# A change to a kernel

A Trainium2 kernel in Tile for eight cores. Each change is traced through the code before it is run; then its result is given, and at the end why.

## The inputs

From the reference program:

~~~python
D_MODEL = 1024
BATCH = 1
SEQ = 1024
DEPTH = 1
GRID_W = 64
CTX_LEN = 256
N_DIR = 2
N_BRANCH = 2
EPS = 1e-6
LRU_WIDTH = 1024
LRU_HEADS = 16
LRU_HEAD_DIM = LRU_WIDTH // LRU_HEADS
LRU_CONV = 4
LRU_C = 8.0
SSD_INNER = 2 * D_MODEL
SSD_HEAD_DIM = 64
SSD_HEADS = SSD_INNER // SSD_HEAD_DIM
SSD_GROUPS = 4
SSD_STATE = 128
SSD_CONV = 4
SSD_CHUNK = 128
SSD_CONV_DIM = SSD_INNER + 2 * SSD_GROUPS * SSD_STATE
FFN_DIM = 2816
FFN_CONV = 3
IN_SIZES = (LRU_WIDTH, LRU_WIDTH, SSD_INNER, SSD_CONV_DIM, N_DIR * SSD_HEADS, N_BRANCH * D_MODEL)
IN_DIM = 2 * LRU_WIDTH + SSD_INNER + SSD_CONV_DIM + N_DIR * SSD_HEADS + N_BRANCH * D_MODEL
kernel_name = "hybrid_rglru_ssd_convffn_dit"
~~~

The reference program's inputs, by name, type and shape, before any split over the cores:

~~~text
x: bfloat16 [1, 1024, 1024]
c: bfloat16 [1, 1024]
ctx: bfloat16 [1, 256, 1024]
c_ctx: bfloat16 [1024]
ada_w: bfloat16 [1, 1024, 6144]
ada_b: bfloat16 [1, 6144]
norm_mix_w: bfloat16 [1, 1024]
norm_ffn_w: bfloat16 [1, 1024]
w_in: bfloat16 [1, 1024, 9280]
lru_conv_w: bfloat16 [1, 4, 1024]
lru_conv_b: bfloat16 [1, 1024]
lru_wa: bfloat16 [1, 2, 16, 64, 64]
lru_ba: bfloat16 [1, 2, 1024]
lru_wx: bfloat16 [1, 2, 16, 64, 64]
lru_bx: bfloat16 [1, 2, 1024]
lru_lambda: bfloat16 [1, 2, 1024]
lru_proj: bfloat16 [1, 1024, 1024]
ssd_conv_w: bfloat16 [1, 4, 3072]
ssd_conv_b: bfloat16 [1, 3072]
ssd_dt_bias: bfloat16 [1, 2, 32]
ssd_a_log: bfloat16 [1, 2, 32]
ssd_d: bfloat16 [1, 32]
ssd_norm_w: bfloat16 [1, 2048]
ssd_proj: bfloat16 [1, 2048, 1024]
w_out: bfloat16 [1, 1024, 1024]
ffn_w_up: bfloat16 [1, 1024, 5632]
ffn_conv_w: bfloat16 [1, 3, 3, 2816]
ffn_conv_b: bfloat16 [1, 2816]
ffn_w_down: bfloat16 [1, 2816, 1024]
final_norm_w: bfloat16 [1024]
~~~

## The kernel

This version passes the check below. Parts that the changes do not touch are left out, as marked.

~~~python
import concourse.bass as bass
from concourse import mybir
from concourse.replica_groups import PhysicalAddress, get_dma_mask_from_physical, logical_to_physical_core_id
F32 = mybir.dt.float32
BF = mybir.dt.bfloat16
AF = mybir.ActivationFunctionType
OP = mybir.AluOpType
EPS = 1e-6
ALL = ("core_a", "core_b", "hbm")
GROUPS = [list(range(8))]
def input_shard_spec():
    return {
        "ada_w": (None, None, ALL),
        "ada_b": (None, ALL),
        "lru_conv_w": (None, None, ALL),
        "lru_conv_b": (None, ALL),
        "lru_wa": (None, None, ALL, None, None),
        "lru_ba": (None, None, ALL),
        "lru_wx": (None, None, ALL, None, None),
        "lru_bx": (None, None, ALL),
        "lru_lambda": (None, None, ALL),
        "ssd_dt_bias": (None, None, ALL),
# ... lines 23 to 27 left out
def kernel(tc, ins, outs):
    nc = tc.nc
    V, S, G, T, D = nc.vector, nc.scalar, nc.gpsimd, nc.tensor, nc.sync
    out = outs[0]
    pid = D.partition_id()
    const = tc.alloc_tile_pool(name="const", bufs=1)
    psp = tc.alloc_tile_pool(name="ps", bufs=8, space=bass.MemoryType.PSUM)
    def bank(shape, dt=F32, nm="bank"):
        return psp.tile(shape, dt, name=nm, tag="bank")
    def ct(shape, dt, nm, pool=None):
        return (pool or const).tile(shape, dt, name=nm, tag=nm)
    def memset(eng, ap, v):
        eng.memset(ap, v)
    w_ssdproj = const.tile([128, 16, 1024], BF, name="w_ssdproj", tag="w32")
    xown = ct([128, 1024], BF, "xown")
    fw_row = ct([128, 1024], BF, "fw_row")
    hpool = tc.alloc_tile_pool(name="hpool", bufs=1, side="right")
    hT = ct([128, 8, 1280], BF, "hT", hpool)
    NW = 1288
    W = ct([128, 8, NW], BF, "W", hpool)
    front = tc.alloc_tile_pool(name="front", bufs=1)
# ... lines 49 to 51 left out
    D.dma_start(out=pa[0:8, :], in_=ins["c"][0, :].rearrange("(k p) -> k p", p=128))
    S.dma_start(out=pa[8:16, :], in_=ins["c_ctx"][:].rearrange("(k p) -> k p", p=128))
    D.dma_start(out=pa[16:22, :], in_=ins["ada_b"][0, :].rearrange("(k p) -> k p", p=128))
    S.dma_start(out=pa[22:30, :], in_=ins["norm_mix_w"][0, :].rearrange("(k p) -> k p", p=128))
    for kk in range(0, 8, 4):
        D.dma_start(out=ada[:, kk:kk + 4, :], in_=ins["ada_w"][0, kk * 128:(kk + 4) * 128, :].rearrange("(k p) c -> p k c", p=128))
    xst = []
    PT = [2, 3, 4, 5, 6, 7, 8, 9, 0, 1]
    for i in (1, 2, 3, 4, 0):
        xt = front.tile([128, 2, 1024], BF, name="xst", tag="xst", bufs=5)
        src = ins["ctx"][0] if i == 0 else ins["x"][0, (i - 1) * 256:i * 256, :]
        S.dma_start(out=xt[:], in_=src.rearrange("(i p) c -> p i c", p=128))
        xst += [xt[:, 0, :], xt[:, 1, :]]
    ZX, ZB = 4096, 6144
    g4 = pid // 2
    CXS, CB, CC, CLX, CZ, CLG, CGT, CDT = 0, 256, 384, 512, 640, 896, 1024, 1280
    w_in = ins["w_in"]
    def ldw(c0, off, n):
        D.dma_start(out=W[:, :, c0:c0 + n], in_=w_in[0, :, bass.ds(off, n)].rearrange("(k p) c -> p k c", p=128))
    ident = ct([128, 128], BF, "ident")
    V.memset(ident[:], 0.0)
    G.affine_select(out=ident[:], in_=ident[:], compare_op=OP.not_equal, fill=1.0, base=0, pattern=[[-1, 128]], channel_multiplier=1)
    ones32 = ct([128, 128], F32, "ones32")
    V.memset(ones32[:], 1.0)
    U32 = ct([128, 128], F32, "U32")
    G.affine_select(out=U32[:], in_=ones32[:], compare_op=OP.is_ge, fill=0.0, base=0, pattern=[[1, 128]], channel_multiplier=-1)
    L32 = ct([128, 128], F32, "L32")
    G.affine_select(out=L32[:], in_=ones32[:], compare_op=OP.is_ge, fill=0.0, base=0, pattern=[[-1, 128]], channel_multiplier=1)
    NEG = -1e30
    mask = ct([128, 2, 4, 128], BF, "mask")
    V.memset(mask[:], 0.0)
    G.affine_select(out=mask[:, 0], in_=mask[:, 0], compare_op=OP.is_ge, fill=NEG, base=0, pattern=[[0, 4], [1, 128]], channel_multiplier=-1)
    G.affine_select(out=mask[:, 1], in_=mask[:, 1], compare_op=OP.is_ge, fill=NEG, base=0, pattern=[[0, 4], [-1, 128]], channel_multiplier=1)
    selm = ct([128, 2, 8], F32, "selm")
    V.memset(selm[:], 0.0)
    for q in range(2):
        for sp in range(3):
            G.affine_select(out=selm[:, q], in_=selm[:, q], compare_op=OP.not_equal, fill=1.0, base=-8 * sp - 32 * q, pattern=[[-1, 8]], channel_multiplier=1)
    onesr = ct([128, 128], BF, "onesr")
    V.memset(onesr[:], 0.0)
# ... lines 92 to 96 left out
    def rsqrt_mean(dst, ssq, n, tmp):
        G.tensor_scalar(tmp, ssq, 1.0 / n, EPS, OP.mult, OP.add)
        G.tensor_tensor(dst, tmp, nhalf[:, 0:ssq.shape[1]], OP.pow)
    ET = mybir.EngineType
# ... lines 101 to 111 left out
    pa_ps = bank([128, 32], BF)
    T.transpose(pa_ps[:], pa[:], ident[0:32, 0:32])
    V.tensor_copy(paT[:], pa_ps[:])
    S.activation(sth[:], paT[:, 0:16], AF.Tanh, scale=0.5)
    V.tensor_scalar(sth[:], sth[:], 0.5, 0.5, OP.mult, OP.add)
    V.tensor_tensor(scT[:].rearrange("p k s -> p s k"), sth[:].rearrange("p (s k) -> p s k", s=2), paT[:, 0:16].rearrange("p (s k) -> p s k", s=2), OP.mult)
    def sumsq(i, eng=None):
        if eng is V:
            junk = front.tile([128, 1024], BF, name="junkV", bufs=1)
            V.scalar_tensor_tensor(junk[:], xst[i], 1.0, xst[i], OP.mult, OP.mult, accum_out=ssq[:, i:i + 1])
            return
        junk = front.tile([128, 1024], BF, name="junkA", bufs=1)
        S.activation(junk[:], xst[i], AF.Square, accum_out=ssq[:, i:i + 1])
    xns, tps = {}, {}
    def rs(i):
        rsqrt_mean(rstd[:, i:i + 2], ssq[:, i:i + 2], 1024.0, rtmp[:, i:i + 2])
    def xn(j, eng):
        xns[j] = front.tile([128, 1024], BF, name="xn", bufs=4)
        if eng is G:
            G.tensor_scalar(xns[j][:], xst[j], rstd[:, j:j + 1], 1.0, OP.mult, OP.mult)
        else:
            V.tensor_scalar(xns[j][:], xst[j], rstd[:, j:j + 1], None, OP.mult)
    def xtrans(j):
        tps[j] = bank([128, 8, 128], BF)
        for k in range(8):
            T.transpose(tps[j][:, k, :], xns[j][:, k * 128:(k + 1) * 128], ident[:])
    def xevac(j, eng):
        dst = hT[:, :, PT[j] * 128:(PT[j] + 1) * 128]
        if eng is S:
            S.copy(dst, tps[j][:])
        else:
            V.tensor_copy(dst, tps[j][:])
    AB = ct([128, 4, 8], F32, "AB")
    mg = ct([128, 2, 8], F32, "mg")
    def modx(half):
        sl = slice(256 + half * 512, 768 + half * 512)
        for k in range(8):
            V.tensor_scalar(hT[:, k, sl], hT[:, k, sl], AB[:, 0, k:k + 1], AB[:, 2, k:k + 1], OP.mult, OP.add)
    gt = ct([128, 8, 256], BF, "gt", hpool)
    xr = ct([128, 80], F32, "xr")
    v4 = lambda t: t[:].rearrange("p (d i h) -> p d i h", d=2, i=10)
    gts, gfs = {}, {}
    def gt_mm(i):
        gts[i] = bank([128, 264])
        for k in range(8):
            T.matmul(gts[i][:], hT[:, k, i * 128:(i + 1) * 128], W[:, k, CGT:CGT + 264], start=(k == 0), stop=(k == 7))
    def gt_act(i):
        gfs[i] = hpool.tile([128, 256], F32, name="gf", bufs=2)
        S.activation(gfs[i][:], gts[i][:, 0:256], AF.Tanh, scale=0.5)
    def gt_dve(i):
        V.tensor_scalar(gt[:, i - 2, :], gfs[i][:], 0.5, 0.5, OP.mult, OP.add)
        V.tensor_tensor(v4(xr)[:, :, i, :], gts[i][:, 256:264].rearrange("p (d h) -> p d h", d=2), dtb[:].rearrange("p (d h) -> p d h", d=2), OP.add)
# ... lines 164 to 171 left out
    with tc.collective(replica_groups=GROUPS, shared_outs=[mods[:]], sems=1) as cc:
# ... lines 173 to 180 left out
        dtb = ct([128, 8], BF, "dtb")
        alog = ct([128, 8], BF, "alog")
        D.dma_start(out=dtb[:], in_=ins["ssd_dt_bias"][0].rearrange("a b -> (a b)").partition_broadcast(128))
        D.dma_start(out=alog[:], in_=ins["ssd_a_log"][0].rearrange("a b -> (a b)").partition_broadcast(128))
# ... lines 185 to 188 left out
        NPB = 96
# ... lines 190 to 192 left out
        def ldrow(src, n):
            r = len(rows)
            rows.extend([0] * n)
            D.dma_start(out=pb[r:r + n, 0:src.shape[-1]], in_=src)
            return r
        scw = ins["ssd_conv_w"]
        scb = ins["ssd_conv_b"]
        R_LCW = ldrow(ins["lru_conv_w"][0], 4)
        R_XCW = ldrow(scw[0, :, bass.ds(pid * 256, 128)], 4)
# ... lines 202 to 204 left out
        R_LCB = ldrow(ins["lru_conv_b"][0:1, :], 1)
        R_BCB = ldrow(scb[0:1, bass.ds(g4 * 128 + 2048, 128)], 1)
        R_CCB = ldrow(scb[0:1, bass.ds(g4 * 128 + 2560, 128)], 1)
        R_BA = ldrow(ins["lru_ba"][0], 2)
        R_BX = ldrow(ins["lru_bx"][0], 2)
        R_LAM = ldrow(ins["lru_lambda"][0], 2)
        R_SNW = ldrow(ins["ssd_norm_w"][0, :].rearrange("(k p) -> k p", p=128), 16)
        R_NFW = ldrow(ins["norm_ffn_w"][0, :].rearrange("(k p) -> k p", p=128), 8)
        fcw = ins["ffn_conv_w"][0].rearrange("a b c -> (a b) c")
        R_FCW = ldrow(fcw[:, 0:128], 9)
        ldrow(fcw[:, 128:256], 9)
        ldrow(fcw[:, 256:352], 9)
        R_FCB = ldrow(ins["ffn_conv_b"][0:1, 0:128], 1)
# ... lines 218 to 221 left out
        D.dma_start(out=dsk[:], in_=ins["ssd_d"][0].partition_broadcast(128))
        brow = ct([128, 384], BF, "brow")
        V.memset(brow[:], 0.0)
        D.dma_start(out=brow[0:1, 0:256], in_=scb[0:1, bass.ds(pid * 256, 256)])
        D.dma_start(out=brow[0:1, 256:384], in_=scb[0:1, bass.ds(g4 * 128 + 2048, 128)])
# ... lines 227 to 233 left out
        D.dma_start(out=w_ssdproj[:], in_=ins["ssd_proj"][0].rearrange("(k p) c -> p k c", p=128))
        D.dma_start(out=xown[:], in_=ins["x"][0, bass.ds(pid * 128, 128), :])
        D.dma_start(out=fw_row[:], in_=ins["final_norm_w"][:].partition_broadcast(128))
# ... lines 237 to 252 left out
        xevac(1, V)
        cc.wait_inc(cc.sems[0], inc, acquire=[mods[:]])
    xevac(3, S)
    xevac(2, V)
# ... lines 257 to 294 left out
    for k in range(8):
        S.activation(hT[:, k, 0:256], hT[:, k, 0:256], AF.Identity, scale=AB[:, 1, k:k + 1], bias=AB[:, 3, k:k + 1])
    for i in (6, 7, 8, 9):
        gt_mm(i)
        gt_act(i)
        gt_dve(i)
    dt_ps = bank([128, 2, 8])
    for i in range(2):
        for k in range(8):
            T.matmul(dt_ps[:, i, :], hT[:, k, i * 128:(i + 1) * 128], W[:, k, CDT:CDT + 8], start=(k == 0), stop=(k == 7))
        V.tensor_tensor(v4(xr)[:, :, i, :], dt_ps[:, i, :].rearrange("p (d h) -> p d h", d=2), dtb[:].rearrange("p (d h) -> p d h", d=2), OP.add)
    nega = ct([128, 8], F32, "nega")
    front_order.__exit__(None, None, None)
    grow = ct([128, 2, 1024], BF, "grow")
    AB2 = ct([128, 2, 8], F32, "AB2")
    gtA = ct([128, 8, 256], BF, "gtA")
    ylA = ct([128, 8, 128], BF, "ylA")
    gA = ct([128, 8, 2, 128], BF, "gA")
    def a2a(dst, src, pattern):
        with tc.collective(replica_groups=GROUPS, shared_outs=[dst], sems=1) as cc:
            inc = cc.remote_dma_broadcast_einops(dst, src, remote_sem=cc.sems[0], rearrange=pattern)
            cc.wait_inc(cc.sems[0], inc, acquire=[dst])
    front.release()
    mix = tc.alloc_tile_pool(name="mix", bufs=1, reuse_waits="tile")
    wk = tc.alloc_tile_pool(name="wk", bufs=2, reuse_waits="tile")
    pe_order = tc.manual_schedule(engines={ET.PE, ET.Activation})
    pe_order.__enter__()
    sm = lambda nm, dt=F32, n=80: ct([128, n], dt, nm, mix)
    a2a(gtA[:], gt[:], "R p S f -> S p R f")
    pb_ps = bank([128, NPB], BF)
    T.transpose(pb_ps[:], pb[:], ident[0:NPB, 0:NPB])
    pbT = ct([128, NPB], F32, "pbT")
    V.tensor_copy(pbT[:], pb_ps[:])
    for q, base in ((0, 16), (1, 40)):
        gb_ = wk.tile([128, 8, 128], BF, name="gbc")
        G.tensor_copy(gb_[:], mg[:, q, :].unsqueeze(2).to_broadcast([128, 8, 128]))
        for half in range(2):
            ps = bank([128, 512])
            for k in range(4):
                T.matmul(ps[:, k * 128:(k + 1) * 128], gb_[:, half * 4 + k, :], ident[:], start=True, stop=True)
            S.copy(grow[:, q, half * 512:(half + 1) * 512], ps[:])
    SEG = [(0, 256, 2), (256, 512, 262), (768, 512, 774)]
    xp = ct([128, 5, 1288], BF, "xp", mix)
    for c0 in (0, 258):
        G.memset(xp[:, :, c0:c0 + (2 if c0 == 0 else 4)], 0.0)
    G.memset(xp[:, :, 1286:1288], 0.0)
    def proj1(col, si, seg, fn):
        t0, n, dst = seg
        ps = bank([128, 512])
        for k in range(8):
            T.matmul(ps[:, 0:n], W[:, k, col:col + 128], hT[:, k, t0:t0 + n], start=(k == 0), stop=(k == 7))
        fn(si, ps, n, dst)
    def proj(m, col, on, segs=None):
        for si, seg in enumerate(segs or SEG):
            proj1(col, si, seg, lambda si, ps, n, dst: on(xp[:, m, dst:dst + n], ps[:, 0:n]))
    glg = ct([128, 1024], BF, "glg", mix)
    def lgproj(half):
        proj1(CLG, half, SEG[1 + half], lambda si, ps, n, dst: S.activation(glg[:, si * 512:(si + 1) * 512], ps[:], AF.Gelu_apprx_tanh))
    proj(4, CLX, V.tensor_copy, SEG[1:2])
    proj(4, CLX, S.copy, SEG[2:3])
    proj(4, CLX, V.tensor_copy, SEG[0:1])
    ax, el, dtt, da = sm("ax"), sm("el"), sm("dtt"), sm("da")
    S.activation(nega[:], alog[:], AF.Exp)
    S.activation(ax[:], xr[:], AF.Abs)
    S.activation(el[:], ax[:], AF.Exp, scale=-1.0)
    lsa = ct([128, 2], F32, "lsa")
    lsb = ct([128, 2], F32, "lsb")
    c4 = ct([128, 2], F32, "c4")
    S.activation(lsa[:], pbT[:, R_LAM:R_LAM + 2], AF.Abs)
    S.activation(lsa[:], lsa[:], AF.Exp, scale=-1.0)
    S.activation(el[:], el[:], AF.Ln, bias=1.0)
    S.activation(lsa[:], lsa[:], AF.Ln, bias=1.0)
    V.scalar_tensor_tensor(dtt[:], xr[:], 0.0, el[:], OP.max, OP.add)
    for d in range(2):
        V.scalar_tensor_tensor(v4(da)[:, d], v4(dtt)[:, d], -1.0, nega[:, d * 4:(d + 1) * 4].unsqueeze(1).to_broadcast([128, 10, 4]), OP.mult, OP.mult)
    ldt = sm("ldt")
    V.tensor_scalar(ldt[:], dtt[:], 1e-18, None, OP.max)
    S.activation(ldt[:], ldt[:], AF.Ln)
    NDG = 20
    diag = ct([128, NDG, 128], BF, "diag", mix)
    for i in range(NDG):
        V.tensor_scalar(diag[:, i, :], ident[:], pbT[:, R_LCW + i:R_LCW + i + 1], None, OP.mult)
    V.tensor_scalar(lsb[:], pbT[:, R_LAM:R_LAM + 2], 0.0, 4.0, OP.min, OP.mult)
    V.scalar_tensor_tensor(c4[:], lsa[:], -4.0, lsb[:], OP.mult, OP.add)
    hb = ct([128, 4], F32, "hb")
    V.tensor_scalar(hb[:], pbT[:, R_BA:R_BA + 4], 0.5, None, OP.mult)
    V.scalar_tensor_tensor(AB2[:, 0, :], m48[:, 32:40, 0], 1.0, pbT[:, R_NFW:R_NFW + 8], OP.add, OP.mult)
    V.tensor_copy(AB2[:, 1, :], m48[:, 24:32, 0])
    for half in range(2):
        lgproj(half)
    u = ct([128, 1280], BF, "u", mix)
    for t0, n, dst in SEG:
        ps = bank([128, 512])
        for j in range(4):
            T.matmul(ps[:, 0:n], diag[:, j, :], xp[:, 4, dst + j - 2:dst + j - 2 + n], start=(j == 0), stop=(j == 3))
        V.tensor_scalar(u[:, t0:t0 + n], ps[:, 0:n], pbT[:, R_LCB:R_LCB + 1], None, OP.add)
    proj(2, CB, V.tensor_copy, SEG[0:1])
    hh = ct([128, 2, 1280], BF, "hh", mix)
    avs, ths, tis = [], [], []
    for d in range(2):
        tr = mix.tile([128, 1280], F32, name="tr")
        ti = mix.tile([128, 1280], BF, name="ti%d" % d)
        for t0, n, dst in SEG:
            ps = bank([128, 512])
            T.matmul(ps[:, 0:n], wg[:, d, 0, :], u[:, t0:t0 + n], start=True, stop=True)
            S.activation(tr[:, t0:t0 + n], ps[:, 0:n], AF.Tanh, scale=0.5, bias=hb[:, d:d + 1])
            ps = bank([128, 512])
            T.matmul(ps[:, 0:n], wg[:, d, 1, :], u[:, t0:t0 + n], start=True, stop=True)
            S.activation(ti[:, t0:t0 + n], ps[:, 0:n], AF.Tanh, scale=0.5, bias=hb[:, 2 + d:3 + d])
        av = ct([128, 1280], F32, "av%d" % d, mix)
        th = ct([128, 1280], BF, "th%d" % d, mix)
        S.activation(av[:], tr[:], AF.Exp, scale=c4[:, d:d + 1], bias=c4[:, d:d + 1])
        S.activation(th[:], tr[:], AF.Tanh, scale=c4[:, d:d + 1], bias=c4[:, d:d + 1])
        sq = mix.tile([128, 1280], BF, name="sq")
        (G if d == 0 else V).tensor_tensor(sq[:], av[:], av[:], OP.mult)
        V.scalar_tensor_tensor(th[:], sq[:], 1.0, th[:], OP.add, OP.mult)
        V.tensor_scalar(th[:], th[:], -0.25, 0.0, OP.mult, OP.max)
        V.scalar_tensor_tensor(ti[:], ti[:], 1.0, u[:], OP.add, OP.mult)
        avs.append(av)
        ths.append(th)
        tis.append(ti)
        if d == 0:
            proj(2, CB, V.tensor_copy, SEG[1:])
            proj(0, CXS, V.tensor_copy, SEG[0:1])
            cs_ps = bank([128, 160])
            T.matmul(cs_ps[:, 0:40], U32[:], da[:, 0:40], start=True, stop=True)
            T.matmul(cs_ps[:, 40:80], L32[:], da[:, 40:80], start=True, stop=True)
            T.matmul(cs_ps[:, 80:160], ones32[:], da[:], start=True, stop=True)
            cs, tot, wst, etot, lmc = sm("cs"), sm("tot"), sm("wst"), sm("etot"), sm("lmc")
            V.tensor_copy(cs[:], cs_ps[:, 0:80])
            S.activation(etot[:], cs_ps[:, 80:160], AF.Exp)
            V.tensor_tensor(tot[:], cs_ps[:, 80:160], cs[:], OP.subtract)
            S.activation(wst[:], tot[:], AF.Exp)
            V.tensor_tensor(wst[:], wst[:], dtt[:], OP.mult)
            V.tensor_tensor(lmc[:], ldt[:], cs[:], OP.subtract)
            ecs = sm("ecs")
            S.activation(ecs[:], cs_ps[:, 0:80], AF.Exp)
            spl = ct([128, 8, 24], BF, "spl", mix)
            spm = ct([128, 8, 56], BF, "spm", mix)
            G.memset(spm[:], 0.0)
            G.memset(spm[:, :, 0:24], 1.0)
            for q, src in enumerate((cs, lmc)):
                rv = src[:].rearrange("p (d i h) -> p d i h", d=2, i=10)[:, :, 2:10, :]
                for sp in range(3):
                    sv = (spl[:, :, sp * 8:(sp + 1) * 8] if q == 0 else spm[:, :, 32 + sp * 8:40 + sp * 8]).rearrange("p c (d h) -> p d c h", d=2)
                    for dd in range(2):
                        V.tensor_copy(sv[:, dd], rv[:, dd])
                        if sp < 2:
                            V.tensor_tensor(rv[:, dd], rv[:, dd], sv[:, dd], OP.subtract)
            csT = ct([128, 1024], BF, "csT", mix)
            lmT = ct([128, 1024], BF, "lmT", mix)
            G.memset(csT[:], 0.0)
            G.memset(lmT[:], 0.0)
    proj(0, CXS, V.tensor_copy, SEG[1:])
    proj(1, CXS + 128, V.tensor_copy)
    for d in range(2):
        av, ti, iu = avs[d], tis[d], ths[d]
        bq = mix.tile([128, 1280], BF, name="bq", tag="sq")
        S.activation(bq[:], ths[d][:], AF.Sqrt)
        V.tensor_tensor(iu[:], ti[:], bq[:], OP.mult)
        if d == 0:
            V.tensor_tensor_scan(hh[:, 0, :], av[:], iu[:], 0.0, OP.mult, OP.add)
        else:
            V.tensor_tensor_scan(hh[:, 1, 0:256][:, ::-1], av[:, 0:256][:, ::-1], iu[:, 0:256][:, ::-1], 0.0, OP.mult, OP.add)
            V.tensor_tensor_scan(hh[:, 1, 256:1280][:, ::-1], av[:, 256:1280][:, ::-1], iu[:, 256:1280][:, ::-1], hh[:, 1, 0:1], OP.mult, OP.add)
    for n, src, dst in ((24, spl, csT), (56, spm, lmT)):
        tq = bank([n, 1024], BF)
        for c in range(8):
            T.transpose(tq[:, c * 128:(c + 1) * 128], src[:, c, :], ident[:])
        V.tensor_copy(dst[0:n, :], tq[:])
    BT = ct([128, 2, 1024], BF, "BT", mix)
    def btq(q, half):
        ps = bank([128, 512])
        base = 262 + half * 512
        for j in range(4):
            T.matmul(ps[:], diag[:, 4 + (2 + q) * 4 + j, :], xp[:, 2 + q, base + j - 2:base + j + 510], start=(j == 0), stop=(j == 3))
        rb = (R_BCB, R_CCB)[q]
        S.activation(BT[:, q, half * 512:(half + 1) * 512], ps[:], AF.Silu, bias=pbT[:, rb:rb + 1])
    btq(0, 0)
    btq(0, 1)
    xB = ct([128, 10, 384], BF, "xB", mix)
    for i in range(10):
        base = 2 + i * 128 if i < 2 else 262 + (i - 2) * 128
        nm = 3 if i < 2 else 2
        ps = bank([128, 384])
        T.matmul(ps[:, 0:nm * 128], onesr[:], brow[:, 0:nm * 128], start=True, stop=False, skip_group_check=True)
        for m in range(nm):
            for j in range(4):
                T.matmul(ps[:, m * 128:(m + 1) * 128], xp[:, m, base + j - 2:base + j + 126], diag[:, 4 + m * 4 + j, :], start=False, stop=(j == 3), skip_group_check=True)
        S.activation(xB[:, i, 0:nm * 128], ps[:, 0:nm * 128], AF.Silu)
        if i == 2:
# ... lines 486 to 490 left out
    yl = mix.tile([128, 1024], BF, name="yl", tag="u")
# ... lines 492 to 497 left out
    prev = [mix.tile([128, 8, 256], BF, name="prev%d" % d, tag=("tr", "av0")[d]) for d in range(2)]
# ... lines 499 to 501 left out
    def state_step(n):
        for d in range(2):
# ... lines 504 to 508 left out
            xw = wk.tile([128, 4, 64], BF, name="xw%d" % d, bufs=3)
# ... lines 510 to 512 left out
            new = wk.tile([128, 256], F32, name="st%d" % d)
# ... lines 514 to 519 left out
    zs = mix.tile([128, 2, 1024], BF, name="zs")
    cbs = mix.tile([128, 8, 128], BF, name="cbs", tag="ti1")
    def cbh(half):
        ps = bank([128, 4, 128])
        for c in range(4):
            cc_ = half * 4 + c
            T.matmul(ps[:, c, :], BT[:, 0, cc_ * 128:(cc_ + 1) * 128], BT[:, 1, cc_ * 128:(cc_ + 1) * 128], start=True, stop=True)
        V.tensor_copy(cbs[:, half * 4:(half + 1) * 4, :], ps[:])
    def zproj(t, half):
        proj1(CZ + t * 128, half, SEG[1 + half], lambda si, ps, n, dst: S.activation(zs[:, t, si * 512:(si + 1) * 512], ps[:], AF.Silu))
# ... lines 530 to 533 left out
    MC = {}
    RB = {}
    av1b = []
    def rows_of(dh):
        if dh < 4:
            t = mix.tile([128, 1024], BF, name="rb%d" % dh, tag=("ti0", "sq", "th0", "th1")[dh])
            RB[dh] = t[:]
        elif dh < 6:
            if dh == 4:
                av1b.append(mix.tile([128, 2, 1024], BF, name="rb45", tag="av1"))
            RB[dh] = av1b[0][:, dh - 4, :]
        else:
            RB[dh] = XE[:, dh - 2, :]
        G.tensor_scalar(RB[dh], csT[:], selm[:, 0, dh:dh + 1], selm[:, 1, dh:dh + 1], OP.mult, OP.add)
    EV = lambda c: XE[:, c // 2, (c % 2) * 512:(c % 2 + 1) * 512]
    def offs(c):
        ps = bank([128, 512])
        for d in range(2):
            T.matmul(ps[:, d * 256:(d + 1) * 256], BT[:, 1, c * 128:(c + 1) * 128], prev[d][:, c, :], start=True, stop=True)
        e4 = EV(c).rearrange("p (d h q) -> p d h q", d=2, h=4)
        V.tensor_tensor(e4, ps[:].rearrange("p (d h q) -> p d h q", d=2, h=4), v4(ecs)[:, :, 2 + c, :].unsqueeze(3).to_broadcast([128, 2, 4, 64]), OP.mult)
    def ssd_args(b):
        half, pr = blocks[b]
        for hq in range(2):
            h = pr * 2 + hq
            es = []
            for d in range(2):
                dh = d * 4 + h
                ps = bank([128, 512])
                T.matmul(ps[:], ident[:], mask[:, d].rearrange("p c l -> p (c l)"), start=True, stop=False, skip_group_check=True)
                for c in range(4):
                    cs_ = slice((half * 4 + c) * 128, (half * 4 + c + 1) * 128)
                    T.matmul(ps[:, c * 128:(c + 1) * 128], lmT[:, cs_], RB[dh][:, cs_], start=False, stop=(c == 3), skip_group_check=True)
                e = wk.tile([128, 512], BF, name="e%d" % d)
                S.activation(e[:], ps[:], AF.Exp)
                es.append(e)
            mt = wk.tile([128, 4, 128], BF, name="mt%d" % hq)
            mf = mt[:].rearrange("p c l -> p (c l)")
            V.tensor_tensor(mf, es[0][:], es[1][:], OP.add)
            V.tensor_tensor(mf, mf, cbs[:, half * 4:(half + 1) * 4, :].rearrange("p c l -> p (c l)"), OP.mult)
            MC[b, hq] = mt
    def ssd_y(b):
        half, pr = blocks[b]
        yp = bank([128, 4, 128])
        for c in range(4):
            for d in range(2):
                T.matmul(yp[:, c, :], EV(half * 4 + c)[:, d * 256 + pr * 128:d * 256 + (pr + 1) * 128], ident[:], start=(c == 0 and d == 0), stop=False, skip_group_check=True)
        for c in range(4):
            for hq in range(2):
                hc = (pr * 2 + hq) * 64
                T.matmul(yp[hq * 64:(hq + 1) * 64, c, :], xB[:, 2 + half * 4 + c, hc:hc + 64], MC[b, hq][:, c, :], start=False, stop=False, skip_group_check=True)
                T.matmul(yp[hq * 64:(hq + 1) * 64, c, :], xB[:, 2 + half * 4 + c, hc:hc + 64], dI[:, pr * 2 + hq, :], start=False, stop=True, skip_group_check=True)
        V.tensor_tensor(gg[:, pr, half * 512:(half + 1) * 512], yp[:].rearrange("p c l -> p (c l)"), zs[:, pr, half * 512:(half + 1) * 512], OP.mult)
    fill = [lambda: btq(1, 0), lambda: btq(1, 1), lambda: cbh(0), lambda: zproj(0, 0), lambda: cbh(1), lambda: zproj(1, 0), lambda: zproj(0, 1), lambda: None, lambda: zproj(1, 1), lambda: None]
    XE = None
    for n in range(10):
        state_step(n)
        fill[n]()
        if n == 1:
            XE = mix.tile([128, 6, 1024], BF, name="XE", tag="xp")
# ... lines 594 to 603 left out
    r1 = tc.alloc_tile_pool(name="r1", bufs=1, side="right", reuse_waits="tile")
    w_lruproj = r1.tile([128, 8, 1024], BF, name="w_lruproj", tag="w16")
    w_out = ct([128, 8, 1024], BF, "w_outt", r1)
    D.dma_start(out=w_lruproj[:], in_=ins["lru_proj"][0].rearrange("(k p) c -> p k c", p=128))
    D.dma_start(out=w_out[:], in_=ins["w_out"][0].rearrange("(k p) c -> p k c", p=128))
# ... lines 609 to 624 left out
    late = tc.alloc_tile_pool(name="late", bufs=1)
    w_up = ct([128, 8, 704], BF, "w_up", late)
    D.dma_start(out=w_up[:, :, 0:352], in_=ins["ffn_w_up"][0, :, bass.ds(pid * 352, 352)].rearrange("(k p) c -> p k c", p=128))
    D.dma_start(out=w_up[:, :, 352:704], in_=ins["ffn_w_up"][0, :, bass.ds(pid * 352 + 2816, 352)].rearrange("(k p) c -> p k c", p=128))
# ... lines 629 to 636 left out
    hsl = lambda half: slice(half * 512, (half + 1) * 512)
# ... lines 638 to 641 left out
    for half in range(2):
        ps = bank([128, 512])
# ... lines 644 to 653 left out
    def merge(half):
        hs = hsl(half)
        V.tensor_tensor(acc[:, hs].rearrange("p (r f) -> p r f", r=4), acc[:, hs].rearrange("p (r f) -> p r f", r=4), gtA[:, half * 4:(half + 1) * 4, 128:256], OP.mult)
        V.tensor_tensor(mb[:, hs], acc[:, hs], mm[:, hs], OP.add)
    def transpose4(q, src):
        tp = bank([128, 4, 128], BF)
        for k in range(4):
            kk = q * 4 + k
            T.transpose(tp[:, k, :], src[:, kk * 128:(kk + 1) * 128], ident[:])
        return tp
    for half in range(2):
        hs = hsl(half)
        for g in range(4):
# ... lines 667 to 676 left out
            if half == 0 and g == 0:
                ps0 = ps
                continue
            if half == 0 and g == 1:
                S.activation(acc[:, hs], ps0[:], AF.Copy, scale=grs[:, 0:1])
            if g == 0:
                S.activation(acc[:, hs], ps[:], AF.Copy, scale=grs[:, 0:1])
            else:
                V.scalar_tensor_tensor(acc[:, hs], ps[:], grs[:, g:g + 1], acc[:, hs], OP.mult, OP.add)
        if half == 0:
            merge(0)
    w_dnA = const.tile([128, 8, 2, 1024], BF, name="w_dnA", tag="w32")
    w_dnB = r1.tile([128, 8, 1024], BF, name="w_dnB", tag="w16")
    wd = ins["ffn_w_down"][0].rearrange("(r q) c -> r q c", q=352)
    D.dma_start(out=w_dnB[0:96, :, :], in_=wd[:, 256:352, :].rearrange("r p c -> p r c"))
    xps = [bank([128, 512]) for half in range(2)]
    tp0 = transpose4(0, mb)
    S.copy(mT[:, 0:4, :], tp0[:])
    merge(1)
    for half in range(2):
        T.matmul(xps[half][:], ident[:], xown[:, hsl(half)], start=True, stop=False, skip_group_check=True)
    for k in range(4):
        for half in range(2):
            T.matmul(xps[half][:], mT[:, k, :], w_out[:, k, hsl(half)], start=False, stop=False, skip_group_check=True)
    tp1 = transpose4(1, mb)
    S.copy(mT[:, 4:8, :], tp1[:])
    for c0, c1 in ((0, 512), (512, 768), (768, 1024)):
        half = c0 // 512
        for k in range(4, 8):
            T.matmul(xps[half][:, c0 - half * 512:c1 - half * 512], mT[:, k, :], w_out[:, k, c0:c1], start=False, stop=(k == 7), skip_group_check=True)
    jk = ct([128, 2, 512], BF, "jk", late)
    x1h = ct([128, 1024], BF, "x1h", late)
    x1f = ct([128, 1024], F32, "x1f", late)
    h2 = [ct([128, 4, 128], BF, "h2%d" % q, late) for q in range(2)]
    h2A = [ct([128, 8, 4, 128], BF, "h2A%d" % q, late) for q in range(2)]
    b2 = ct([128, 8], BF, "b2", late)
    ubias = ct([128, 6], F32, "ubias", late)
    rdiag = ct([128, 128], BF, "rdiag", late)
    s1 = ct([128, 3], F32, "n1s", late)
    s2 = ct([128, 1], F32, "n1t", late)
    n1 = ct([128, 1], F32, "n1r", late)
    V.tensor_copy(b2[:], AB2[:, 1, :])
    jf = jk[:].rearrange("p a b -> p (a b)")
    for i, (c0, c1) in enumerate(((0, 512), (512, 768), (768, 1024))):
        half = c0 // 512
        pv = xps[half][:, c0 - half * 512:c1 - half * 512]
        S.activation(jf[:, c0:c1], pv, AF.Square, scale=1.0 / 32.0, accum_out=s1[:, i:i + 1])
        V.tensor_copy(x1h[:, c0:c1], pv)
        if i == 1:
            V.scalar_tensor_tensor(s1[:, 0:1], s1[:, 0:1], EPS, s1[:, 1:2], OP.add, OP.add)
    MS = (128, 128, 96)
    ub_ps = bank([128, 6])
    for uv in range(2):
        for m in range(3):
            c0 = uv * 352 + m * 128
            for k in range(8):
                T.matmul(ub_ps[0:MS[m], uv * 3 + m:uv * 3 + m + 1], w_up[:, k, c0:c0 + MS[m]], b2[:, k:k + 1], start=(k == 0), stop=(k == 7))
    with tc.collective(replica_groups=GROUPS, shared_outs=[h2A[0][:], h2A[1][:]], sems=2) as cc:
        incs = []
        V.tensor_tensor(s2[:], s1[:, 0:1], s1[:, 2:3], OP.add)
        G.tensor_tensor(n1[:], s2[:], nhalf[:, 0:1], OP.pow)
        V.tensor_scalar(rdiag[:], ident[:], n1[:], None, OP.mult)
        for q in range(2):
            tp = bank([128, 4, 128])
            for k in range(4):
                kk = q * 4 + k
                T.matmul(tp[:, k, :], x1h[:, kk * 128:(kk + 1) * 128], rdiag[:], start=True, stop=True)
            if q == 0:
                S.copy(h2[q][:], tp[:])
            else:
                V.tensor_copy(h2[q][:], tp[:])
            incs.append(cc.remote_dma_broadcast_einops(h2A[q][:], h2[q][:], remote_sem=cc.sems[q], repeat="R p k f -> S p R k f"))
        warm = bank([128, 512])
        for k in range(13):
            T.matmul(warm[:], ident[:], x1h[:, 0:512], start=True, stop=True)
        V.tensor_copy(ubias[:, 0:2], ub_ps[:, 0:2])
        V.tensor_copy(ubias[:, 3:5], ub_ps[:, 3:5])
        V.tensor_copy(ubias[0:96, 2:3], ub_ps[0:96, 2:3])
        V.tensor_copy(ubias[0:96, 5:6], ub_ps[0:96, 5:6])
        for k in range(8):
            V.tensor_scalar(w_up[:, k, :], w_up[:, k, :], AB2[:, 0, k:k + 1], None, OP.mult)
        for half in range(2):
            S.copy(x1f[:, hsl(half)], xps[half][:])
        for q in range(2):
            cc.wait_inc(cc.sems[q], incs[q], acquire=[h2A[q][:]])
    G.memset(w_dnA[0:1, 0, 0, 0:2], 0.0)
    for t in range(2):
        D.dma_start(out=w_dnA[:, :, t, :], in_=wd[:, t * 128:t * 128 + 128, :].rearrange("r p c -> p r c"))
    fdiag = ct([128, 9, 128], BF, "fdiag", r1)
    for i in range(9):
        V.tensor_scalar(fdiag[:, i, :], ident[:], pbT[:, R_FCW + 9 + i:R_FCW + 10 + i], None, OP.mult)
    vv = ct([128, 3, 1024], BF, "vv", late)
    glu = [ct([128, 1024], BF, "glu%d" % m, late) for m in range(3)]
    gluA = [ct([128, 8, 128], BF, "gluA%d" % m, late) for m in range(3)]
    ug = ct([128, 2, 512], BF, "ug", late)
    G.memset(glu[2][96:128, :], 0.0)
    def up_mm(ps, m, uv, half, ks):
        M = MS[m]
        c0 = uv * 352 + m * 128
        for k in ks:
            T.matmul(ps[0:M, :], w_up[:, k, c0:c0 + M], h2A[k // 4][:, half * 4:(half + 1) * 4, k % 4, :], start=(k == 0), stop=(k == 7))
    def up_evac(ps, m, uv, half):
        M = MS[m]
        bias = ubias[0:M, uv * 3 + m:uv * 3 + m + 1]
        if uv == 0:
            S.activation(upad[0:M, m, 1 + half * 8:9 + half * 8, 1:65], ps[0:M, :].rearrange("p (a b) -> p a b", b=64), AF.Identity, bias=bias)
        else:
            S.activation(vv[0:M, m, hsl(half)], ps[0:M, :], AF.Identity, bias=bias)
    def gelu(m, half, src):
        M = MS[m]
        S.activation(ug[0:M, half, :], src, AF.Gelu_apprx_tanh, bias=pbT[0:M, R_FCB + m:R_FCB + m + 1])
    def gmul(m, half):
        M = MS[m]
        V.tensor_tensor(glu[m][0:M, hsl(half)], ug[0:M, half, :], vv[0:M, m, hsl(half)], OP.mult)
    def send(m):
        a2a(gluA[m][:], glu[m][:].rearrange("p (s f) -> p s f", s=8), "R p S f -> S p R f")
    def up(m, uv):
        for half in range(2):
            ps = bank([128, 512])
            up_mm(ps, m, uv, half, range(8))
            up_evac(ps, m, uv, half)
    caccs = {m: ct([128, 16, 64], F32, "cacc%d" % m, late) for m in (2, 0)}
    def tap(m, j):
        M = MS[m]
        src = upad[0:M, m, j // 3:j // 3 + 16, j % 3:j % 3 + 64]
        w = pbT[0:M, R_FCW + m * 9 + j:R_FCW + m * 9 + j + 1]
        ca = caccs[m][0:M]
        if j == 0:
            V.tensor_scalar(ca, src, w, None, OP.mult)
        else:
            V.scalar_tensor_tensor(ca, src, w, ca, OP.mult, OP.add)
    cflat = lambda m, half: caccs[m][0:MS[m], half * 8:(half + 1) * 8, :].rearrange("p a b -> p (a b)")
    pss = [bank([128, 512]) for half in range(2)]
    for ks in (range(0, 4), range(4, 8)):
        for half in range(2):
            up_mm(pss[half], 2, 0, half, ks)
            if 7 in ks:
                up_evac(pss[half], 2, 0, half)
    up(0, 0)
    up(1, 0)
    up(2, 1)
    for j in range(9):
        tap(2, j)
    for half in range(2):
        gelu(2, half, cflat(2, half))
    up(0, 1)
    up(1, 1)
    cps = [bank([128, 512]) for half in range(2)]
    for half in range(2):
# ... lines 826 to 830 left out
    for half in range(2):
# ... lines 832 to 835 left out
    for half in range(2):
        gelu(0, half, cflat(0, half))
    for half in range(2):
        gmul(0, half)
    with tc.collective(replica_groups=GROUPS, shared_outs=[gluA[0][:], gluA[1][:]], sems=2) as cc:
        incs = []
        for m in range(2):
            if m == 1:
                for half in range(2):
                    gelu(1, half, cps[half][:])
                    gmul(1, half)
            incs.append(cc.remote_dma_broadcast_einops(gluA[m][:], glu[m][:].rearrange("p (s f) -> p s f", s=8), remote_sem=cc.sems[m], rearrange="R p S f -> S p R f"))
        for m in range(2):
            cc.wait_inc(cc.sems[m], incs[m], acquire=[gluA[m][:]])
    yps = [bank([128, 512]) for half in range(2)]
    for t in (2, 0):
        M = MS[t]
        for n in range(16):
            r, half = n // 2, n % 2
            T.matmul(yps[half][:], gluA[t][0:M, r, :], (w_dnA[:, r, t, hsl(half)] if t < 2 else w_dnB[0:96, r, hsl(half)]), start=(t == 2 and r == 0), stop=False, skip_group_check=True)
    x2 = ct([128, 1024], F32, "x2", late)
    q1 = ct([128, 3], F32, "n2s", late)
    q2 = ct([128, 1], F32, "n2t", late)
    n2 = ct([128, 1], F32, "n2r", late)
    for i, (c0, c1) in enumerate(((0, 512), (512, 768), (768, 1024))):
        half = c0 // 512
        pv = yps[half][:, c0 - half * 512:c1 - half * 512]
        for r in range(8):
            T.matmul(pv, gluA[1][:, r, :], w_dnA[:, r, 1, c0:c1], start=False, stop=(r == 7), skip_group_check=True)
        V.tensor_tensor(x2[:, c0:c1], pv, grow[:, 1, c0:c1], OP.mult)
        V.tensor_tensor(x2[:, c0:c1], x2[:, c0:c1], x1f[:, c0:c1], OP.add)
        S.activation(jk[:].rearrange("p a b -> p (a b)")[:, c0:c1], x2[:, c0:c1], AF.Square, scale=1.0 / 32.0, accum_out=q1[:, i:i + 1])
        if i == 1:
            V.scalar_tensor_tensor(q1[:, 0:1], q1[:, 0:1], EPS, q1[:, 1:2], OP.add, OP.add)
    V.tensor_tensor(q2[:], q1[:, 0:1], q1[:, 2:3], OP.add)
    G.tensor_tensor(n2[:], q2[:], nhalf[:, 0:1], OP.pow)
    yo = [ct([128, 512], BF, "yo%d" % q, late) for q in range(2)]
    yA = [h2A[q][:].rearrange("p r k f -> p r (k f)") for q in range(2)]
    ov = out[0].rearrange("(r p) c -> p r c", p=128)
    for q in range(2):
        V.scalar_tensor_tensor(yo[q][:], x2[:, hsl(q)], n2[:], fw_row[:, hsl(q)], OP.mult, OP.mult)
    late_order.__exit__(None, None, None)
    with tc.collective(replica_groups=GROUPS, shared_outs=[h2A[0][:], h2A[1][:]], sems=2) as cc:
        for arm in tc.SwitchCoreId([ET.Pool], n=256):
            rank = arm.logical % 8
            base = arm.logical - rank
            phys = [logical_to_physical_core_id(base + r, arm.node_id_4, trn_type="TRN2") for r in range(8)]
            masks = [get_dma_mask_from_physical(phys[r], phys[0]) for r in range(8)]
            if rank:
                to = PhysicalAddress.from_phys(phys[0], node_id=arm.node_id_4)
                for q in range(2):
                    cc.remote_dma(yA[q][:, rank, :], yo[q][:], remote_sem=cc.sems[q], pid=to.pnc, routing_id=to.rid, dma_engine_mask=masks[rank])
            else:
                cc.wait_entry_barrier(synchronizes=[h2A[0][:], h2A[1][:]])
                for q in range(2):
                    cc.wait_inc(cc.sems[q], sum(bin(m).count("1") for m in masks[1:]), acquire=[h2A[q][:]])
        for q in range(2):
            D.dma_start(out=ov[:, 0:1, hsl(q)], in_=yo[q][:].unsqueeze(1))
            D.dma_start(out=ov[:, 1:8, hsl(q)], in_=yA[q][:, 1:8, :])
    late.release()
    r1.release()
    psp.release()
    const.release()
~~~

## The check

Each version is built for the chip and then run in the instruction-level simulator with its race detector on. The run must end, and the outputs must be finite and agree with the reference within bounds. A version can fail by a data race, a semaphore race, a deadlock, NaN or inf, wrong values, a read of memory that it has not written, or a refusal by the build. The simulator fills memory that was never written with NaN and refuses most reads of bytes that still belong to an earlier tile. Tile gives a tile its slot at its first write; tiles of one tag take their slots in the order in which the code first writes them, while other ready work may be reordered; a deadlock over slots is found when the kernel is built. The race detector takes semaphore waits and drains, with what follows from them, as order. Queue order serves between TensorE's matmuls and transposes, except in the row-tile case below; on another engine it does not order a compute instruction's write after an earlier compute instruction's read, whatever the distance. It also counts as data races, when nothing orders them, two engines on one PSUM bank and 32-partition quadrant, reads included; two matmuls from different row tiles of one tiling mode into one bank and quadrant; and two Pool instructions in which different Q7 cores both read or both write the same 16 partitions, the cores being counted from each operand's start partition. A wait on an engine's compute instruction covers its earlier compute instructions. Most reads of SBUF or PSUM bytes last written under another tensor's name are refused, padding included.

## Change 1, to the kernel above

~~~diff
--- before.py
+++ after.py
@@ -78,10 +78,9 @@
     L32 = ct([128, 128], F32, "L32")
     G.affine_select(out=L32[:], in_=ones32[:], compare_op=OP.is_ge, fill=0.0, base=0, pattern=[[-1, 128]], channel_multiplier=1)
     NEG = -1e30
-    mask = ct([128, 2, 4, 128], BF, "mask")
+    mask = ct([128, 4, 128], BF, "mask")
     V.memset(mask[:], 0.0)
-    G.affine_select(out=mask[:, 0], in_=mask[:, 0], compare_op=OP.is_ge, fill=NEG, base=0, pattern=[[0, 4], [1, 128]], channel_multiplier=-1)
-    G.affine_select(out=mask[:, 1], in_=mask[:, 1], compare_op=OP.is_ge, fill=NEG, base=0, pattern=[[0, 4], [-1, 128]], channel_multiplier=1)
+    G.affine_select(out=mask[:], in_=mask[:], compare_op=OP.is_ge, fill=NEG, base=0, pattern=[[0, 4], [1, 128]], channel_multiplier=-1)
     selm = ct([128, 2, 8], F32, "selm")
     V.memset(selm[:], 0.0)
     for q in range(2):
@@ -298,11 +297,6 @@
         gt_mm(i)
         gt_act(i)
         gt_dve(i)
-    dt_ps = bank([128, 2, 8])
-    for i in range(2):
-        for k in range(8):
-            T.matmul(dt_ps[:, i, :], hT[:, k, i * 128:(i + 1) * 128], W[:, k, CDT:CDT + 8], start=(k == 0), stop=(k == 7))
-        V.tensor_tensor(v4(xr)[:, :, i, :], dt_ps[:, i, :].rearrange("p (d h) -> p d h", d=2), dtb[:].rearrange("p (d h) -> p d h", d=2), OP.add)
     nega = ct([128, 8], F32, "nega")
     front_order.__exit__(None, None, None)
     grow = ct([128, 2, 1024], BF, "grow")
@@ -353,8 +347,12 @@
     proj(4, CLX, V.tensor_copy, SEG[1:2])
     proj(4, CLX, S.copy, SEG[2:3])
     proj(4, CLX, V.tensor_copy, SEG[0:1])
+    dt_ps = bank([128, 2, 8])
+    for i in range(2):
+        for k in range(8):
+            T.matmul(dt_ps[:, i, :], hT[:, k, i * 128:(i + 1) * 128], W[:, k, CDT:CDT + 8], start=(k == 0), stop=(k == 7))
+        V.tensor_tensor(v4(xr)[:, :, i, :], dt_ps[:, i, :].rearrange("p (d h) -> p d h", d=2), dtb[:].rearrange("p (d h) -> p d h", d=2), OP.add)
     ax, el, dtt, da = sm("ax"), sm("el"), sm("dtt"), sm("da")
-    S.activation(nega[:], alog[:], AF.Exp)
     S.activation(ax[:], xr[:], AF.Abs)
     S.activation(el[:], ax[:], AF.Exp, scale=-1.0)
     lsa = ct([128, 2], F32, "lsa")
@@ -365,8 +363,6 @@
     S.activation(el[:], el[:], AF.Ln, bias=1.0)
     S.activation(lsa[:], lsa[:], AF.Ln, bias=1.0)
     V.scalar_tensor_tensor(dtt[:], xr[:], 0.0, el[:], OP.max, OP.add)
-    for d in range(2):
-        V.scalar_tensor_tensor(v4(da)[:, d], v4(dtt)[:, d], -1.0, nega[:, d * 4:(d + 1) * 4].unsqueeze(1).to_broadcast([128, 10, 4]), OP.mult, OP.mult)
     ldt = sm("ldt")
     V.tensor_scalar(ldt[:], dtt[:], 1e-18, None, OP.max)
     S.activation(ldt[:], ldt[:], AF.Ln)
@@ -382,6 +378,9 @@
     V.tensor_copy(AB2[:, 1, :], m48[:, 24:32, 0])
     for half in range(2):
         lgproj(half)
+    S.activation(nega[:], alog[:], AF.Exp)
+    for d in range(2):
+        V.scalar_tensor_tensor(v4(da)[:, d], v4(dtt)[:, d], -1.0, nega[:, d * 4:(d + 1) * 4].unsqueeze(1).to_broadcast([128, 10, 4]), OP.mult, OP.mult)
     u = ct([128, 1280], BF, "u", mix)
     for t0, n, dst in SEG:
         ps = bank([128, 512])
@@ -446,12 +445,17 @@
             G.memset(csT[:], 0.0)
             G.memset(lmT[:], 0.0)
     proj(0, CXS, V.tensor_copy, SEG[1:])
-    proj(1, CXS + 128, V.tensor_copy)
+    bqs = []
+    def root(d):
+        bqs.append(mix.tile([128, 1280], BF, name="bq%d" % d, tag=("sq", "tr")[d]))
+        S.activation(bqs[d][:], ths[d][:], AF.Sqrt)
+    proj(1, CXS + 128, S.copy, SEG[0:1])
+    root(0)
+    proj(1, CXS + 128, S.copy, SEG[1:])
+    root(1)
     for d in range(2):
         av, ti, iu = avs[d], tis[d], ths[d]
-        bq = mix.tile([128, 1280], BF, name="bq", tag="sq")
-        S.activation(bq[:], ths[d][:], AF.Sqrt)
-        V.tensor_tensor(iu[:], ti[:], bq[:], OP.mult)
+        V.tensor_tensor(iu[:], ti[:], bqs[d][:], OP.mult)
         if d == 0:
             V.tensor_tensor_scan(hh[:, 0, :], av[:], iu[:], 0.0, OP.mult, OP.add)
         else:
@@ -560,12 +564,16 @@
             for d in range(2):
                 dh = d * 4 + h
                 ps = bank([128, 512])
-                T.matmul(ps[:], ident[:], mask[:, d].rearrange("p c l -> p (c l)"), start=True, stop=False, skip_group_check=True)
+                if d == 0:
+                    T.matmul(ps[:], ident[:], mask[:].rearrange("p c l -> p (c l)"), start=True, stop=False, skip_group_check=True)
                 for c in range(4):
                     cs_ = slice((half * 4 + c) * 128, (half * 4 + c + 1) * 128)
-                    T.matmul(ps[:, c * 128:(c + 1) * 128], lmT[:, cs_], RB[dh][:, cs_], start=False, stop=(c == 3), skip_group_check=True)
+                    T.matmul(ps[:, c * 128:(c + 1) * 128], lmT[:, cs_], RB[dh][:, cs_], start=(d == 1 and c == 0), stop=(c == 3), skip_group_check=True)
                 e = wk.tile([128, 512], BF, name="e%d" % d)
                 S.activation(e[:], ps[:], AF.Exp)
+                if d == 1:
+                    ev = e[:].rearrange("p (c l) -> p c l", c=4)
+                    G.affine_select(out=ev, in_=ev, compare_op=OP.is_ge, fill=0.0, base=0, pattern=[[0, 4], [-1, 128]], channel_multiplier=1)
                 es.append(e)
             mt = wk.tile([128, 4, 128], BF, name="mt%d" % hq)
             mf = mt[:].rearrange("p c l -> p (c l)")
@@ -707,8 +715,8 @@
     jk = ct([128, 2, 512], BF, "jk", late)
     x1h = ct([128, 1024], BF, "x1h", late)
     x1f = ct([128, 1024], F32, "x1f", late)
-    h2 = [ct([128, 4, 128], BF, "h2%d" % q, late) for q in range(2)]
-    h2A = [ct([128, 8, 4, 128], BF, "h2A%d" % q, late) for q in range(2)]
+    h2 = [ct([128, 2, 128], BF, "h2%d" % q, late) for q in range(4)]
+    h2A = [ct([128, 8, 2, 128], BF, "h2A%d" % q, late) for q in range(4)]
     b2 = ct([128, 8], BF, "b2", late)
     ubias = ct([128, 6], F32, "ubias", late)
     rdiag = ct([128, 128], BF, "rdiag", late)
@@ -731,17 +739,17 @@
             c0 = uv * 352 + m * 128
             for k in range(8):
                 T.matmul(ub_ps[0:MS[m], uv * 3 + m:uv * 3 + m + 1], w_up[:, k, c0:c0 + MS[m]], b2[:, k:k + 1], start=(k == 0), stop=(k == 7))
-    with tc.collective(replica_groups=GROUPS, shared_outs=[h2A[0][:], h2A[1][:]], sems=2) as cc:
+    with tc.collective(replica_groups=GROUPS, shared_outs=[t[:] for t in h2A], sems=4) as cc:
         incs = []
         V.tensor_tensor(s2[:], s1[:, 0:1], s1[:, 2:3], OP.add)
         G.tensor_tensor(n1[:], s2[:], nhalf[:, 0:1], OP.pow)
         V.tensor_scalar(rdiag[:], ident[:], n1[:], None, OP.mult)
-        for q in range(2):
-            tp = bank([128, 4, 128])
-            for k in range(4):
-                kk = q * 4 + k
+        for q in range(4):
+            tp = bank([128, 2, 128])
+            for k in range(2):
+                kk = q * 2 + k
                 T.matmul(tp[:, k, :], x1h[:, kk * 128:(kk + 1) * 128], rdiag[:], start=True, stop=True)
-            if q == 0:
+            if q % 2 == 0:
                 S.copy(h2[q][:], tp[:])
             else:
                 V.tensor_copy(h2[q][:], tp[:])
@@ -757,7 +765,7 @@
             V.tensor_scalar(w_up[:, k, :], w_up[:, k, :], AB2[:, 0, k:k + 1], None, OP.mult)
         for half in range(2):
             S.copy(x1f[:, hsl(half)], xps[half][:])
-        for q in range(2):
+        for q in range(4):
             cc.wait_inc(cc.sems[q], incs[q], acquire=[h2A[q][:]])
     G.memset(w_dnA[0:1, 0, 0, 0:2], 0.0)
     for t in range(2):
@@ -774,7 +782,7 @@
         M = MS[m]
         c0 = uv * 352 + m * 128
         for k in ks:
-            T.matmul(ps[0:M, :], w_up[:, k, c0:c0 + M], h2A[k // 4][:, half * 4:(half + 1) * 4, k % 4, :], start=(k == 0), stop=(k == 7))
+            T.matmul(ps[0:M, :], w_up[:, k, c0:c0 + M], h2A[k // 2][:, half * 4:(half + 1) * 4, k % 2, :], start=(k == 0), stop=(k == 7))
     def up_evac(ps, m, uv, half):
         M = MS[m]
         bias = ubias[0:M, uv * 3 + m:uv * 3 + m + 1]
@@ -806,13 +814,13 @@
         else:
             V.scalar_tensor_tensor(ca, src, w, ca, OP.mult, OP.add)
     cflat = lambda m, half: caccs[m][0:MS[m], half * 8:(half + 1) * 8, :].rearrange("p a b -> p (a b)")
-    pss = [bank([128, 512]) for half in range(2)]
-    for ks in (range(0, 4), range(4, 8)):
-        for half in range(2):
-            up_mm(pss[half], 2, 0, half, ks)
+    order = [(2, 0), (2, 1), (0, 0), (0, 1)]
+    pss = {o: bank([128, 512]) for o in order}
+    for ks in ((0, 1), (2, 3), (4, 5), (6, 7)):
+        for m, half in order:
+            up_mm(pss[m, half], m, 0, half, ks)
             if 7 in ks:
-                up_evac(pss[half], 2, 0, half)
-    up(0, 0)
+                up_evac(pss[m, half], m, 0, half)
     up(1, 0)
     up(2, 1)
     for j in range(9):
@@ -869,13 +877,14 @@
             V.scalar_tensor_tensor(q1[:, 0:1], q1[:, 0:1], EPS, q1[:, 1:2], OP.add, OP.add)
     V.tensor_tensor(q2[:], q1[:, 0:1], q1[:, 2:3], OP.add)
     G.tensor_tensor(n2[:], q2[:], nhalf[:, 0:1], OP.pow)
-    yo = [ct([128, 512], BF, "yo%d" % q, late) for q in range(2)]
-    yA = [h2A[q][:].rearrange("p r k f -> p r (k f)") for q in range(2)]
+    yo = ct([128, 1024], BF, "yo", late)
+    yA = [t[:].rearrange("p r k f -> p r (k f)") for t in h2A]
     ov = out[0].rearrange("(r p) c -> p r c", p=128)
-    for q in range(2):
-        V.scalar_tensor_tensor(yo[q][:], x2[:, hsl(q)], n2[:], fw_row[:, hsl(q)], OP.mult, OP.mult)
+    qs = lambda q: slice(q * 256, (q + 1) * 256)
+    for q in range(4):
+        V.scalar_tensor_tensor(yo[:, qs(q)], x2[:, qs(q)], n2[:], fw_row[:, qs(q)], OP.mult, OP.mult)
     late_order.__exit__(None, None, None)
-    with tc.collective(replica_groups=GROUPS, shared_outs=[h2A[0][:], h2A[1][:]], sems=2) as cc:
+    with tc.collective(replica_groups=GROUPS, shared_outs=[t[:] for t in h2A], sems=4) as cc:
         for arm in tc.SwitchCoreId([ET.Pool], n=256):
             rank = arm.logical % 8
             base = arm.logical - rank
@@ -883,15 +892,15 @@
             masks = [get_dma_mask_from_physical(phys[r], phys[0]) for r in range(8)]
             if rank:
                 to = PhysicalAddress.from_phys(phys[0], node_id=arm.node_id_4)
-                for q in range(2):
-                    cc.remote_dma(yA[q][:, rank, :], yo[q][:], remote_sem=cc.sems[q], pid=to.pnc, routing_id=to.rid, dma_engine_mask=masks[rank])
+                for q in range(4):
+                    cc.remote_dma(yA[q][:, rank, :], yo[:, qs(q)], remote_sem=cc.sems[q], pid=to.pnc, routing_id=to.rid, dma_engine_mask=masks[rank])
             else:
-                cc.wait_entry_barrier(synchronizes=[h2A[0][:], h2A[1][:]])
-                for q in range(2):
+                cc.wait_entry_barrier(synchronizes=[t[:] for t in h2A])
+                for q in range(4):
                     cc.wait_inc(cc.sems[q], sum(bin(m).count("1") for m in masks[1:]), acquire=[h2A[q][:]])
-        for q in range(2):
-            D.dma_start(out=ov[:, 0:1, hsl(q)], in_=yo[q][:].unsqueeze(1))
-            D.dma_start(out=ov[:, 1:8, hsl(q)], in_=yA[q][:, 1:8, :])
+        for q in range(4):
+            D.dma_start(out=ov[:, 1:8, qs(q)], in_=yA[q][:, 1:8, :])
+        D.dma_start(out=ov[:, 0:1, :], in_=yo[:].unsqueeze(1))
     late.release()
     r1.release()
     psp.release()
~~~

### Trace

1. The diff, hunk by hunk.
 - `mask` shrinks to `[128, 4, 128]`, keeping only the forward select.
 - The `dt_ps` block moves behind the three `proj(4, ...)` calls (a "bank" tile, `xr` columns i = 0, 1).
 - `nega` and the `da` loop move behind `lgproj`.
 - `bq` becomes `bq0` (tag "sq") and `bq1` (tag "tr"). `proj(1)` is evacuated by `S.copy`.
 - `ssd_args`: for d = 1 the mask matmul goes, `start` moves to c = 0, and a Pool `affine_select` on `e` follows the Exp.
 - `h2`/`h2A` become four tiles each, with `sems=4`, `tp` `[128, 2, 128]` and `h2A[k // 2]`.
 - `pss` becomes four banks walked in four k pairs.
 - `yo` becomes one tile, with four quarter sends and a separate row 0 store.

2. Does `dt_ps` still have its sources? `W` and `hT` are read by later `proj` calls, so both live. Columns 0:256 of `hT` were modulated earlier. Both `V.tensor_tensor(v4(xr)[:, :, i, :], ...)` precede `S.activation(ax[:], xr[:], AF.Abs)`. The i = 1 matmul's start clears bits, not the i = 0 data, as the Trainium skill's PSUM page states, and Tile serializes VectorE's read against TensorE's write in that bank. This place is sound.

3. Is `da` late anywhere? Its first reader is `T.matmul(cs_ps[:, 0:40], U32[:], da[:, 0:40], ...)` inside d = 0, after `lgproj` and the new loop. `dtt` is only read between. `nega` is written by Exp immediately before. Order holds.

4. Can the "sq"/"tr" slots cycle? The "sq" order is sq(d=0), sq(d=1), `bq0`, then `rb1`. `bq0` waits for VectorE's last use of sq(d=1), which needs only ScalarE's d = 1 Exp and Tanh, earlier in the manual order. "tr" is tr(0), tr(1), `bq1`, `prev0`; readers of tr(1) are the earlier ScalarE `av` and `th` instructions. The slot has 5120 bytes, `bq1` needs 2560. `prev0` waits for VectorE's read of `bq1`, which needs no state step. No cycle.

5. Is the d = 1 PSUM group started properly? For c = 0, `start=True` clears the bank's bits and writes columns 0:128. c = 1 writes 128:256, where bits are clear, and overwrites; c = 3 does so on 384:512. All 512 columns are written before Exp. For d = 0 the mask matmul starts the bank and the four products add. Accumulation is sound.

6. Does the new select keep the correct triangle? Partition is s and the inner index is l; base 0, multiplier 1 and step -1 give s - l >= 0. The deleted `mask[:, 1]` had the same pattern. Pool reads and writes SBUF `e`, a legal operand; ScalarE writes it first, and VectorE's add waits for Pool under Tile's dependencies. The final triangle is right.

7. What does Exp now see in the discarded triangle? `lmT` rows 0:24 are ones and `RB` carries the split `cs` there; rows 32:56 carry `lmc` against ones from `selm[:, 1]`. The bank holds cs[l] + ldt[s] - cs[s]. For d = 1, `cs` comes from `L32`, which keeps row k >= column l: a suffix sum of `da`. `da` = -dtt * exp(alog), always negative or zero.
 For s = 127, l = 0 the difference is the sum of `da[0..126]`, at most 0: harmless. For s = 0, l = 127 it is minus that same sum: positive, over 127 steps. A middle pair, s = 32 and l = 96, gathers 64 steps.

8. How large is that? fp32 exp overflows beyond about 88.7. With pre-softplus near zero, dtt is about 0.69; with exp(alog) = 1 the 127 steps give 88.0, and `ldt` subtracts 0.37. Spread in `xr` raises mean softplus to about 0.8, giving near 102. With exp(alog) = 8 a mean dtt of 0.09 suffices: 127 * 0.72 = 91. Only uniformly small products stay finite. The draws of `ssd_a_log` and `ssd_dt_bias` are not printed, so the margin is not proved, but 8 heads by 8 chunks per core offer many chances.

9. Did the old line prevent this? The deleted d = 1 mask matmul put -1e30 into the bank before Exp, so the discarded triangle became 0. Now `S.activation(e[:], ps[:], AF.Exp)` runs first and may write inf to `e`. The Trainium skill's ScalarE page gives +Inf for exp of +Inf only, and no clamp to a finite maximum is stated that would save it. The select then fills those cells with 0.0, so sums afterwards may be finite; inf nevertheless exists on the way. d = 0 keeps its mask and is unaffected.

10. Do the four `h2A` pieces cover k = 0..7? k = 0 reads tile 0 row 0, k = 5 tile 2 row 1, k = 7 tile 3 row 1; senders fill kk = 2q + k. Each has its own semaphore and wait. `xps` 2, `ub_ps` 1, `tp` 4 and `warm` 1 make 8 banks, freed by copies in the same block. Four `pss` banks fit after those. SBUF totals do not grow.

11. Does the gather match? `yA[q][:, rank, :]` has 2 * 128 = 256 columns, equal to `yo[:, qs(q)]`; q = 3 covers 768:1024. Each semaphore waits for the mask bits of seven senders, and the entry barrier names all four tiles. Row 0 is stored from the whole `yo`. This closes.

12. Weighing: slots, banks, semaphores and indices close. The remaining fault is the unmasked d = 1 Exp, met in the first `ssd_args` block whose decay sum passes 88. It depends on drawn values not printed and on inf on the way counting, so it is likely rather than certain. The forecast is inf there; a pass would rest on the select replacing every such cell.

Verdict before the run: it produces NaN or inf (chance of passing: 42 in 100).

### Result

The version produced NaN or inf.

~~~text
concourse.bass_interp.WorkerFailure: Worker process crashed during simulation: 1 (exit code 1), 3 (exit code 1), 6 (exit code 1), 7 (exit code 1)
Worker 1 raised bass_rust.NonfiniteError: dt.float32@bank_1483_set:[[512, 128], [1, 512]]_acted has 14409 nonfinite elements, 21.98638916015625%
(The other workers' errors are in this exception's `raised`, and on stderr.)
~~~

## Trying a fix

Steps 7 to 9 found this fault. On worker 1, `bank_1483` is likely a d = 1 `ps` entering `AF.Exp`: 14409 of 128 * 512 = 65536 results are nonfinite, 21.99 percent, below the 32512 cells (four strict triangles of 8128) that the later select discards.

~~~diff
--- before.py
+++ after.py
@@ -570,4 +570,6 @@
                     cs_ = slice((half * 4 + c) * 128, (half * 4 + c + 1) * 128)
                     T.matmul(ps[:, c * 128:(c + 1) * 128], lmT[:, cs_], RB[dh][:, cs_], start=(d == 1 and c == 0), stop=(c == 3), skip_group_check=True)
+                if d == 1:
+                    V.tensor_scalar(ps[:], ps[:], 30.0, None, OP.min)
                 e = wk.tile([128, 512], BF, name="e%d" % d)
                 S.activation(e[:], ps[:], AF.Exp)
~~~

Exp now sees at most 30, so about 1e13, finite in bf16, and the select still zeroes that triangle. Kept cells hold a nonpositive decay sum plus `ldt`, far below 30, so they stay exact. VectorE writes fp32 into PSUM after all four products, and Exp waits for it; no tile or slot is added. The risk is a second fault in the four-way sends or `pss` banks that the inf hid. Chance of passing: 88 in 100.

The patched version passed the check.

The pass confirms that the d = 1 Exp was the nonfinite activation and that no second fault stood behind it. The patch cures the fault: Exp receives at most 30, and the select still decides the triangle. It keeps the one-plane mask and the dropped mask matmul, and gives up a direct step from TensorE to Exp, since VectorE now writes the bank between them. The cap removes the nonfinite activation result that the check refuses; the select zeroes the discarded cells with or without it. It was not run on a chip.

## Why change 1 failed

The deciding rule comes from the message: a nonfinite activation result stops the run, even if a later line would erase it. Before the change, the -1e30 of `mask[:, 1]` entered the d = 1 bank ahead of Exp, so the discarded cells came out as 0.

On a chip the select would replace every such cell with 0.0 before `mt` is formed, so only the checker objects (not run).

The trace in hindsight. Step 9 decided it, on the arithmetic of step 7.

False words:
- Step 8, "8 heads by 8 chunks per core": `dh = d * 4 + h` gives d = 1 four heads, so 4 * 8 = 32 head-chunks.
- Step 9, "no clamp to a finite maximum is stated": the Trainium skill's ScalarE page says out-of-range inputs are clamped to ±max. The message shows the simulator returning nonfinite values all the same.
- Step 10, "freed by copies": `warm` has no copy; only its own matmuls use it.
- Step 12, "a pass would rest on the select replacing every such cell": the run stops at the activation, before the select, so replacing the cells could not give a pass.

Step 8 rested on a guess about inputs whose drawn values are not printed; the result settles that sums did exceed the limit. The trace named no second fault. The patched version keeps every hunk of the change and adds only the cap, which supports steps 2 to 6, 10 and 11, though no run tested a hunk alone.

To carry over. When a mask moves from before an Exp to a select after it, bound the exponent over the discarded cells, since the check stops on a nonfinite activation result even if a later line erases it.
